# A change to a kernel

A Trainium2 kernel in raw Bass for eight cores. Each change is traced through the code before it is run; then its result is given, and at the end why.

## The inputs

From the reference program:

~~~python
D_MODEL = 2048
BATCH = 1
SEQ = 16384
DEPTH = 2
DEC_BATCH = 8
DEC_SEQ = 32
PAST_LEN = 1024
N_MIXERS = 2
N_CONV_LAYERS = (DEPTH + 1) // 2
N_POOL_LAYERS = DEPTH // 2
CONV_WIDTH = 3
CONV_HIST = CONV_WIDTH - 1
POOL_WINDOWS = (2, 4, 8, 16)
POOL_GROUPS = len(POOL_WINDOWS)
POOL_GC = D_MODEL // POOL_GROUPS
POOL_HIST = max(POOL_WINDOWS) - 1
D_FF = 4 * D_MODEL
EPS = 1e-6
def setup_inputs(seed: int = 0) -> dict:
    key = jax.random.key(seed)
    ks = jax.random.split(key, 16)
    f32 = jnp.float32
    D = D_MODEL
    return {
        "x_prompt": jax.random.normal(ks[0], (BATCH, SEQ, D), f32),
        "x_sample": jax.random.normal(ks[1], (DEC_BATCH, DEC_SEQ, D), f32),
        "cache_conv": jax.random.normal(ks[2], (N_CONV_LAYERS, DEC_BATCH, CONV_HIST, D), f32),
        "cache_pool": jax.random.normal(ks[3], (N_POOL_LAYERS, DEC_BATCH, POOL_HIST, D), f32),
        "mix_norm": 1.0 + 0.02 * jax.random.normal(ks[4], (DEPTH, D), f32),
        "ffn_norm": 1.0 + 0.02 * jax.random.normal(ks[5], (DEPTH, D), f32),
        "conv_w_in": jax.random.normal(ks[6], (N_CONV_LAYERS, D, 3 * D), f32) * D ** -0.5,
        "conv_w": jax.random.normal(ks[7], (N_CONV_LAYERS, CONV_WIDTH, D), f32) * CONV_WIDTH ** -0.5,
        "conv_w_out": jax.random.normal(ks[8], (N_CONV_LAYERS, D, D), f32) * D ** -0.5,
        "pool_w": jax.random.normal(ks[9], (N_POOL_LAYERS, POOL_GROUPS, POOL_GC, POOL_GC), f32) * POOL_GC ** -0.5,
        "pool_scale": 1.0 + 0.02 * jax.random.normal(ks[10], (N_POOL_LAYERS, D), f32),
        "ffn_w1": jax.random.normal(ks[11], (DEPTH, D, D_FF), f32) * D ** -0.5,
        "ffn_w2": jax.random.normal(ks[12], (DEPTH, D_FF, D), f32) * D_FF ** -0.5,
        "final_norm": 1.0 + 0.02 * jax.random.normal(ks[13], (D,), f32),
    }
~~~

## The kernel

This version passes the check below.

~~~python
import numpy as np
from contextlib import ExitStack
import concourse.bass as bass
import concourse.mybir as mybir
from concourse.bass_utils import run_bass_kernel_spmd
F32 = mybir.dt.float32
BF16 = mybir.dt.bfloat16
AF = mybir.ActivationFunctionType
ALU = mybir.AluOpType
D, DFF, NPC, NS = 2048, 8192, 2048, 32
NCORES = 8
KC, HG, NG, PGC = D // 128, 8, DFF // 1024, D // 512
CONV_HIST, POOL_HIST = 2, 15
HALO = CONV_HIST + POOL_HIST
EPS = 1e-6
WINDOWS = (2, 4, 8, 16)
P, T, W = 3, 700, 350
NB, NMAIN, NSQ, NRT, NQ, NXS = 8, 6, 8, 3, 3, 6
ZLAG = 4
NSLAB = 160
G_MIX0, G_MIX1, G_FFN0, G_FFN1, G_FIN, PSCALE, TAP = 0, 1, 2, 3, 4, 5, 6
NVEC = 9
GAIN = (G_MIX0, G_FFN0, G_MIX1, G_FFN1, G_FIN)
LASTP = HALO + NPC - 2 * T
SEGS = [[(0, T)], [(0, T)], [(0, LASTP), (LASTP, T - LASTP)]]
SAMP0 = LASTP
UW = T + 4
QH = 16 + POOL_HIST
QW = 2 * QH + W
SW = QW
NSTATE = 2 * HALO
def pieces(p, s):
    c0, c1 = s * W, (s + 1) * W
    return [(max(c0, a), min(c1, a + n) - max(c0, a), k)
            for k, (a, n) in enumerate(SEGS[p]) if a < c1 and c0 < a + n]
def make_items():
    out, due = [], []
    count = 0
    def put(item):
        out.append(item)
    def tile(item):
        nonlocal count
        put(item)
        count += 1
        while due and due[0][0] <= count:
            put(due.pop(0)[1])
    def later(lag, *new):
        for item in new:
            due.append((count + lag, item))
        due.sort(key=lambda d: d[0])
    def flush(i, s):
        for d in [d for d in due if d[1][0] in ("ss", "rc") and d[1][2:4] == (i, s)]:
            due.remove(d)
            put(d[1])
    def summed(p, i, s, m, lag):
        later(lag, ("ss", p, i, s, m))
        if m == KC - 1:
            later(lag + 2, ("rc", p, i, s))
    for s in range(2):
        for m in range(KC):
            put(("z0", 0, m, s))
            put(("ss", 0, 0, s, m))
        put(("rc", 0, 0, s))
    for p in range(P):
        n = 0
        for mp in range(KC // 2):
            for kind in (1, 2, 0):
                for s in range(2):
                    for j in range(2):
                        tile(("in", p, mp, kind, s, j))
                        n += 1
                        if p > 0 and n == 4:
                            flush(4, 1)
                        if p > 0 and 4 < n <= 4 + KC:
                            put(("fin", p - 1, n - 5, 1))
        for blk in range(2):
            for s in range(2):
                for m in range(8 * blk, 8 * blk + 8):
                    tile(("wo", p, m, s))
                    summed(p, 1, s, m, 3)
        for l in range(2):
            i = 2 * l + 1
            if l == 1:
                flush(3, 0)
            else:
                flush(1, 0)
            for n in range(2 * HG):
                tile(("h", p, l, n // HG, n % HG, 0))
                if l == 1 and n == 1:
                    flush(2, 1)
                for k in range(KC):
                    if l == 1 and n == 1 + 15 * k // KC:
                        tile(("pw", p, k, 1))
                        if k >= ZLAG:
                            summed(p, 3, 1, k - ZLAG, 3)
            if l == 1:
                put(("pwend", p, 1))
                for m in range(KC - ZLAG, KC):
                    summed(p, 3, 1, m, 3)
            flush(i, 1)
            for n in range(2 * HG):
                tile(("h", p, l, n // HG, n % HG, 1))
            for g in range(2, NG):
                for m in range(KC):
                    for s in range(2):
                        tile(("f", p, l, g - 2, m, s))
                for q in range(4):
                    for s in range(2):
                        for j in range(2):
                            tile(("h", p, l, g, 2 * q + j, s))
            norm = 2 if l == 0 else 4
            pools = {7 + 5 * k // 4: k for k in range(KC)} if l == 0 else {}
            for s in range(2):
                for n in range(2 * KC):
                    g, m = NG - 2 + n // KC, n % KC
                    tile(("f", p, l, g, m, s))
                    if g == NG - 1:
                        summed(p, norm, s, m, 6 if norm == 4 and s == 0 else 3)
                    if s == 0 and l == 1 and p < P - 1 and n < KC:
                        for b in range(2):
                            put(("z0", p + 1, n, b))
                            summed(p + 1, 0, b, n, 3)
                    if s == 1 and n in pools:
                        k = pools[n]
                        tile(("pw", p, k, 0))
                        if p == P - 1:
                            tile(("ph", p, k, 0))
                        if k >= ZLAG:
                            summed(p, 3, 0, k - ZLAG, 3)
                    if s == 1 and l == 1 and n >= 8 and n % 3 != 2:
                        k = (n - 8) - (n - 8 + 2) // 3
                        if k < KC:
                            put(("fin", p, k, 0))
                    if s == 1 and l == 0 and n == 28:
                        put(("pwend", p, 0))
                        for m in range(KC - ZLAG, KC):
                            summed(p, 3, 0, m, 3)
    flush(4, 1)
    for m in range(KC):
        put(("fin", P - 1, m, 1))
    return out
def slab_of(item):
    k = item[0]
    if k == "in":
        _, p, mp, kind, s, j = item
        return p * NSLAB + 3 * mp + (1, 2, 0).index(kind), j
    if k == "wo":
        _, p, m, s = item
        return p * NSLAB + 24 + m // 2, m % 2
    if k in ("h", "f"):
        _, p, l, g, a, s = item
        at = (8 * g - 4 if g > 1 else 4 * g) if k == "h" else (8 * g + 8 if g < NG - 2 else 4 * g + 32)
        n = p * NSLAB + 32 + 64 * l + at
        return (n + a // 2, a % 2) if k == "h" else (n + a // 4, a % 4)
    return None
ITEMS = make_items()
SLAB_LAST = {slab_of(it)[0]: it for it in ITEMS if slab_of(it)}
class Engine:
    def __init__(self, e):
        self.e, self.seen = e, {}
    def wait_ge(self, sem, value):
        if self.e is not None and self.seen.get(sem.name, 0) < value:
            self.seen[sem.name] = value
            self.e.wait_ge(sem, value)
class Skip:
    def __getattr__(self, name):
        return lambda *a, **k: self
def build_program():
    nc = bass.Bass("TRN2", target_bir_lowering=False)
    def dram(name, shape, kind="ExternalInput"):
        return nc.dram_tensor(name, shape, F32, kind=kind).ap()
    xin = dram("xin", [P, 128, KC, T])
    cvec = dram("cvec", [128, NVEC * KC])
    posv_d = dram("posv", [128, POOL_HIST])
    hist_d = dram("hist", [128, KC, HALO])
    w_all = dram("w_all", [NSLAB, 128, 4096])
    w_pool = dram("w_pool", [4, 128, 2048])
    y_out = dram("y_out", [P, 128, KC, T], kind="ExternalOutput")
    state_out = dram("state_out", [128, KC, NSTATE], kind="ExternalOutput")
    with ExitStack() as es:
        def sb(name, shape, dt):
            return es.enter_context(nc.sbuf_tensor(name, shape, dt))
        def semaphore(name):
            return es.enter_context(nc.semaphore(name))
        x = sb("x", [128, KC, T], F32)
        z = sb("z", [128, KC, T], BF16)
        scr = sb("scr", [128, 2 * HG, T], BF16)
        slabs = [sb(f"slab{i}", [128, 4096], BF16) for i in range(NB)]
        pslab = [sb(f"pslab{i}", [128, PGC, 512], BF16) for i in range(2)]
        mix = sb("mix", [128, 6 * UW], F32)
        cs, ub, cv = ([mix[:, (2 * a + j) * UW:(2 * a + j + 1) * UW] for j in range(2)] for a in range(3))
        xs = [mix[:, i * UW:i * UW + T] for i in range(NXS)]
        qb = [mix[:, i * QW:(i + 1) * QW] for i in range(NQ)]
        sm = [mix[:, NQ * QW + i * SW:NQ * QW + (i + 1) * SW] for i in range(2)]
        r0, r0sq, r = sb("r0", [128, T], F32), sb("r0sq", [128, T], F32), sb("r", [128, T], F32)
        rs = [sb(f"rs{s}", [128, W], F32) for s in range(2)]
        sq = [sb(f"sq{i}", [128, W], BF16) for i in range(NSQ)]
        rt = [sb(f"rt{i}", [128, W], F32) for i in range(NRT)]
        cvs = sb("cvs", [128, NVEC * KC], F32)
        ones = sb("ones", [128, 128], BF16)
        posv = sb("posv_sb", [128, POOL_HIST], F32)
        tab = sb("tab", [128, 4, POOL_HIST], F32)
        hist = sb("hist_sb", [128, KC, HALO], F32)
        zhb = sb("zhb", [128, KC, POOL_HIST], BF16)
        ut = sb("ut", [128, KC, CONV_HIST], F32)
        qt = sb("qt", [128, KC, POOL_HIST], F32)
        qh = sb("qh", [128, KC, POOL_HIST], F32)
        st = sb("st", [128, KC, NSTATE], F32)
        ps = es.enter_context(nc.psum_tensor("ps", [128, 8, 512], F32))
        mm_done = semaphore("mm_done")
        act_done = semaphore("act_done")
        dve_done = semaphore("dve_done")
        pool_done = semaphore("pool_done")
        const_in = semaphore("const_in")
        slab_full = [semaphore(f"slab_full{i}") for i in range(NB)]
        pslab_full = [semaphore(f"pslab_full{i}") for i in range(2)]
        x_in = [semaphore(f"x_in{i}") for i in range(8)]
        xs_in = [semaphore(f"xs_in{i}") for i in range(NXS)]
        y_sent = [semaphore(f"y_sent{s}") for s in range(2)]
        state_sent = semaphore("state_sent")
        at = {}
        bank = {}
        slot = {}
        def gv(i, m):
            return cvs[:, i * KC + m:i * KC + m + 1]
        def cols(s):
            return slice(s * W, (s + 1) * W)
        def source(p, m):
            return x[:, m, :] if p == 0 else xs[m % NXS]
        def source_in(p, m, s):
            if p == 0:
                return x_in[4 * s + m // 4], 16
            i = m % NXS
            return xs_in[i], 16 * ((p - 1) * -(-(KC - i) // NXS) + m // NXS + 1)
        def pslab_no(p, m, s):
            return 8 * p + 4 * s + m // PGC
        def q_pieces(p, s):
            got, o = [], 0
            for c, n, k in pieces(p, s):
                got.append((c, n, k, o + QH))
                o += QH + n
            return got
        def tensor(eng, e):
            done = n = 0
            users = {}
            def tick(inst, *names):
                nonlocal done
                inst.then_inc(mm_done, 1)
                done += 1
                for name in names:
                    at[name] = (mm_done, done)
            def tile(item):
                nonlocal n
                b = n % NMAIN
                if b in users:
                    eng.wait_ge(*at.get(("out",) + users[b], (dve_done, 0)))
                users[b], bank[item] = item, b
                n += 1
                return b
            def dense(item, view, j, rhs, nk, s):
                b = tile(item)
                for k in range(nk):
                    inst = e.matmul(ps[:, b, :W], view[:, k, j * 128:(j + 1) * 128], rhs[:, k, cols(s)],
                                    start=k == 0, stop=k == nk - 1)
                tick(inst, ("mm",) + item)
            eng.wait_ge(*at.get(("consts",), (dve_done, 0)))
            for it in ITEMS:
                kind, p = it[0], it[1]
                if kind in ("in", "wo", "h", "f"):
                    sl, j = slab_of(it)
                    s = it[4] if kind == "in" else it[-1]
                    eng.wait_ge(slab_full[sl % NB], 16 * (sl // NB + 1))
                if kind == "in":
                    eng.wait_ge(*at.get(("z0", p, KC - 1, s), (dve_done, 0)))
                    dense(it, slabs[sl % NB][:, :].rearrange("p (k n) -> p k n", k=KC), j, z, KC, s)
                elif kind == "wo":
                    eng.wait_ge(*at.get(("y", p, KC - 1, s), (dve_done, 0)))
                    dense(it, slabs[sl % NB][:, :].rearrange("p (k n) -> p k n", k=KC), j, scr, KC, s)
                elif kind == "h":
                    eng.wait_ge(*at.get(("z", p, 2 * it[2] + 1, KC - 1, s), (act_done, 0)))
                    dense(it, slabs[sl % NB][:, :].rearrange("p (k n) -> p k n", k=KC), j, z, KC, s)
                elif kind == "f":
                    l, g = it[2], it[3]
                    eng.wait_ge(*at.get(("h", p, l, g, HG - 1, s), (act_done, 0)))
                    dense(it, slabs[sl % NB][:, :].rearrange("p (k n) -> p k n", k=HG), j,
                          scr[:, (g % 2) * HG:(g % 2 + 1) * HG, :], HG, s)
                elif kind == "pw":
                    _, p, m, s = it
                    v, g = pslab_no(p, m, s), m // PGC
                    eng.wait_ge(pslab_full[v % 2], 16 * (v // 2 + 1))
                    eng.wait_ge(*at.get(("z", p, 2, 4 * g + 3, s), (act_done, 0)))
                    dense(it, pslab[v % 2], m % PGC, z[:, g * PGC:(g + 1) * PGC, :], PGC, s)
                elif kind == "ph":
                    _, p, m, s = it
                    v, g = pslab_no(p, m, s), m // PGC
                    b = tile(it)
                    for k in range(PGC):
                        inst = e.matmul(ps[:, b, :POOL_HIST], pslab[v % 2][:, k, (m % PGC) * 128:(m % PGC + 1) * 128],
                                        zhb[:, g * PGC + k, :], start=k == 0, stop=k == PGC - 1)
                    tick(inst, ("mm",) + it)
                elif kind == "ss":
                    _, p, i, s, m = it
                    if m == 0:
                        if ("ss", s) in users:
                            eng.wait_ge(*at.get(("rs",) + users["ss", s], (act_done, 0)))
                        users["ss", s] = (p, i, s)
                    eng.wait_ge(*at.get(("sq", p, i, m, s), (act_done, 0)))
                    tick(e.matmul(ps[:, 6 + s, :W], ones[:, :], sq[slot.get((p, i, m, s), 0)][:, :],
                                  start=m == 0, stop=m == KC - 1), ("ss", p, i, s, m))
        def scalar(eng, e):
            done = nsq = nq = 0
            squared = {}
            held = {}
            def tick(inst, *names):
                nonlocal done
                inst.then_inc(act_done, 1)
                done += 1
                for name in names:
                    at[name] = (act_done, done)
            def square(p, i, m, s, src):
                nonlocal nsq
                b = nsq % NSQ
                if b in squared:
                    eng.wait_ge(*at.get(("ss",) + squared[b], (mm_done, 0)))
                squared[b], slot[p, i, m, s] = (p, i, s, m), b
                nsq += 1
                tick(e.activation(out=sq[b][:, :], in_=src, func=AF.Square), ("sq", p, i, m, s))
            def next_norm(p, i, m, s):
                eng.wait_ge(*at.get(("x", p, i, m, s), (dve_done, 0)))
                if i < 4:
                    read = {1: ("in", p, KC // 2 - 1, 0, s, 1), 2: ("h", p, 0, NG - 1, HG - 1, s),
                            3: ("ph" if p == P - 1 and s == 0 else "pw", p, m // PGC * PGC + 3, s)}[i]
                    eng.wait_ge(*at.get(("mm",) + read, (mm_done, 0)))
                    tick(e.activation(out=z[:, m, cols(s)], in_=x[:, m, cols(s)], func=AF.Copy, scale=gv(GAIN[i], m)),
                         ("z", p, i, m, s))
                square(p, i, m, s, x[:, m, cols(s)])
            eng.wait_ge(const_in, 48)
            for it in ITEMS:
                kind, p = it[0], it[1]
                if kind == "z0":
                    _, p, m, s = it
                    eng.wait_ge(*source_in(p, m, s))
                    square(p, 0, m, s, source(p, m)[:, cols(s)])
                elif kind == "in" and it[3] == 2 and it[4] == 1:
                    _, p, mp, _, _, j = it
                    m, u = 2 * mp + j, ub[j]
                    eng.wait_ge(*at.get(("z0", p, KC - 1, 1), (dve_done, 0)))
                    eng.wait_ge(*at.get(("taps", p, mp - 1, j), (dve_done, 0)))
                    eng.wait_ge(*at.get(("consts",), (dve_done, 0)))
                    for k, (a, n) in enumerate(SEGS[p]):
                        tick(e.activation(out=u[:, a + 2 * k:a + 2 * k + 2], func=AF.Copy,
                                          in_=ut[:, m, :] if k == 0 else hist[:, m, 0:CONV_HIST]), ("u hist", p, m))
                    eng.wait_ge(*at.get(("u", p, mp, j, 1), (dve_done, 0)))
                    eng.wait_ge(*at.get(("y", p, m - 2, 1), (dve_done, 0)))
                    for k, (a, n) in enumerate(SEGS[p]):
                        o = a + 2 * (k + 1)
                        tick(e.activation(out=cv[j][:, a:a + n], in_=u[:, o:o + n], func=AF.Copy, scale=gv(TAP + 2, m)),
                             ("tap", p, mp, j))
                    end = SEGS[p][0][1]
                    eng.wait_ge(*at.get(("u hist", p, m), (act_done, 0)))
                    tick(e.activation(out=ut[:, m, :], in_=u[:, end:end + 2], func=AF.Copy), ("u read", p, mp, j))
                    if p == P - 1:
                        e.activation(out=st[:, m, 0:2], in_=u[:, end:end + 2], func=AF.Copy)
                        tick(e.activation(out=st[:, m, 2:4], in_=u[:, SAMP0 + NS + 2:SAMP0 + NS + 4], func=AF.Copy),
                             ("u read", p, mp, j))
                elif kind == "wo":
                    next_norm(p, 1, it[2], it[3])
                elif kind == "h":
                    _, p, l, g, hc, s = it
                    if g >= 2:
                        eng.wait_ge(*at.get(("mm", "f", p, l, g - 2, KC - 1, s), (mm_done, 0)))
                    elif l == 1:
                        eng.wait_ge(*at.get(("mm", "f", p, 0, NG - 2 + g, KC - 1, s), (mm_done, 0)))
                    else:
                        eng.wait_ge(*at.get(("mm", "wo", p, KC - 1, s), (mm_done, 0)))
                    eng.wait_ge(*at.get(("rt",) + it, (dve_done, 0)))
                    tick(e.activation(out=scr[:, (g % 2) * HG + hc, cols(s)], in_=rt[slot.get(it, 0)][:, :],
                                      func=AF.Square), it)
                elif kind == "f" and it[3] == NG - 1:
                    next_norm(p, 2 + 2 * it[2], it[4], it[5])
                elif kind == "pw":
                    _, p, m, s = it
                    b = slot.get(it, 0)
                    q = qb[b]
                    eng.wait_ge(*at.get(("y", p, KC - 1, 1), (dve_done, 0)))
                    if b in held and held[b][1] == p:
                        eng.wait_ge(*at.get(("x", p, 3) + held[b][2:], (dve_done, 0)))
                    held[b] = it
                    for c, n, k, o in q_pieces(p, s):
                        tick(e.activation(out=q[:, o - POOL_HIST:o], in_=qt[:, m, :] if k == 0 else qh[:, m, :],
                                          func=AF.Copy), ("q hist",) + it)
                    eng.wait_ge(*at.get(("q",) + it, (dve_done, 0)))
                    eng.wait_ge(*at.get(("q hist",) + it, (act_done, 0)))
                    c, n, k, o = q_pieces(p, s)[0]
                    tick(e.activation(out=qt[:, m, :], in_=q[:, o + n - POOL_HIST:o + n], func=AF.Copy),
                         ("q tail",) + it)
                    if m >= ZLAG:
                        next_norm(p, 3, m - ZLAG, s)
                elif kind == "pwend":
                    for m in range(KC - ZLAG, KC):
                        next_norm(p, 3, m, it[2])
                elif kind == "ph":
                    _, p, m, s = it
                    eng.wait_ge(*at.get(("mm",) + it, (mm_done, 0)))
                    tick(e.activation(out=qh[:, m, :], in_=ps[:, bank[it], :POOL_HIST], func=AF.Copy,
                                      scale=gv(PSCALE, m)), ("out",) + it)
                elif kind == "ss" and it[4] == KC - 1:
                    _, p, i, s, m = it
                    eng.wait_ge(*at.get(it, (mm_done, 0)))
                    if ("rs", s) in held:
                        eng.wait_ge(*at.get(("r",) + held["rs", s], (dve_done, 0)))
                    held["rs", s] = (p, i, s)
                    tick(e.activation(out=rs[s][:, :], in_=ps[:, 6 + s, :W], func=AF.Sqrt, scale=1.0 / D, bias=EPS),
                         ("rs", p, i, s))
        def vector(eng, e):
            done = nrt = nq = 0
            squared, pooled = {}, {}
            def tick(inst, *names):
                nonlocal done
                inst.then_inc(dve_done, 1)
                done += 1
                for name in names:
                    at[name] = (dve_done, done)
            def add_to_x(it, i, m, s):
                eng.wait_ge(*at.get(("mm",) + it, (mm_done, 0)))
                eng.wait_ge(dve_done, summed.get((m, s), 0))
                tick(e.tensor_tensor(out=x[:, m, cols(s)], in0=ps[:, bank[it], :W], in1=x[:, m, cols(s)], op=ALU.add),
                     ("x", it[1], i, m, s), ("out",) + it)
                summed[m, s] = done
            def taps(p, mp, j):
                m = 2 * mp + j
                eng.wait_ge(*at.get(("tap", p, mp, j), (act_done, 0)))
                for t in (1, 0):
                    for k, (a, n) in enumerate(SEGS[p]):
                        o = a + 2 * k + t
                        tick(e.scalar_tensor_tensor(out=cv[j][:, a:a + n], in0=ub[j][:, o:o + n], scalar=gv(TAP + t, m),
                                                    in1=cv[j][:, a:a + n], op0=ALU.mult, op1=ALU.add),
                             ("taps", p, mp, j))
                    eng.wait_ge(dve_done, done)
            def pool_end(p, m, s):
                b = pooled[m]
                eng.wait_ge(*at.get(("less", p, m, s), (pool_done, 0)))
                eng.wait_ge(dve_done, sums_done[m])
                for c, n, k, o in q_pieces(p, s):
                    tick(e.scalar_tensor_tensor(out=x[:, m, c:c + n], in0=sm[b][:, o:o + n], scalar=1.0 / WINDOWS[m // PGC],
                                                in1=x[:, m, c:c + n], op0=ALU.mult, op1=ALU.add), ("x", p, 3, m, s))
                summed[m, s] = done
            summed, sums_done = {}, {}
            tick(e.memset(ones[:, :], 1.0))
            tick(e.memset(ut[:, :, :], 0.0))
            tick(e.memset(qt[:, :, :], 0.0))
            eng.wait_ge(const_in, 48)
            tick(e.tensor_copy(out=zhb[:, :, :], in_=hist[:, :, CONV_HIST:]))
            for g, w in enumerate(WINDOWS):
                tick(e.tensor_scalar(out=tab[:, g, :], in0=posv[:, :], scalar1=float(w), scalar2=1.0 / w,
                                     op0=ALU.min, op1=ALU.mult))
            eng.wait_ge(dve_done, done)
            tick(e.reciprocal(out=tab[:, :, :], in_=tab[:, :, :]), ("consts",))
            for it in ITEMS:
                kind, p = it[0], it[1]
                if kind == "z0":
                    _, p, m, s = it
                    eng.wait_ge(*source_in(p, m, s))
                    eng.wait_ge(*at.get(("mm", "h", p - 1, 1, NG - 1, HG - 1, s), (mm_done, 0)))
                    tick(e.tensor_scalar(out=z[:, m, cols(s)], in0=source(p, m)[:, cols(s)], scalar1=gv(G_MIX0, m),
                                         scalar2=None, op0=ALU.mult), it)
                elif kind == "rc":
                    _, p, i, s = it
                    to = r0 if i == 0 else r
                    eng.wait_ge(*at.get(("rs", p, i, s), (act_done, 0)))
                    if i == 0:
                        eng.wait_ge(*at.get(("cvr", p - 1, KC // 2 - 1, 1), (pool_done, 0)))
                    tick(e.reciprocal(out=to[:, cols(s)], in_=rs[s][:, :]), ("r", p, i, s))
                    eng.wait_ge(dve_done, done)
                    if i == 0:
                        tick(e.tensor_tensor(out=r0sq[:, cols(s)], in0=r0[:, cols(s)], in1=r0[:, cols(s)], op=ALU.mult))
                        eng.wait_ge(dve_done, done)
                elif kind == "in":
                    _, p, mp, kd, s, j = it
                    b, m = bank.get(it, 0), 2 * mp + j
                    if kd == 0 and s == 0 and j == 0:
                        taps(p, mp, 1)
                    eng.wait_ge(*at.get(("mm",) + it, (mm_done, 0)))
                    if kd == 1:
                        eng.wait_ge(*at.get(("sq", p, 0, KC - 1, 1), (act_done, 0)))
                        tick(e.tensor_tensor(out=cs[j][:, cols(s)], in0=ps[:, b, :W], in1=r0sq[:, cols(s)], op=ALU.mult),
                             ("out",) + it, ("c", p, mp, s, j))
                    elif kd == 2:
                        eng.wait_ge(*at.get(("c", p, mp, s, j), (dve_done, 0)))
                        eng.wait_ge(*at.get(("u read", p, mp - 1, j), (act_done, 0)))
                        for c, n, k in pieces(p, s):
                            o = c + 2 * (k + 1)
                            tick(e.tensor_tensor(out=ub[j][:, o:o + n], in0=cs[j][:, c:c + n],
                                                 in1=ps[:, b, c - s * W:c - s * W + n], op=ALU.mult),
                                 ("out",) + it, ("u", p, mp, j, s))
                        if s == 1 and j == 1:
                            taps(p, mp, 0)
                    else:
                        eng.wait_ge(*at.get(("cvr", p, mp, j), (pool_done, 0)))
                        eng.wait_ge(*at.get(("mm", "f", p - 1, 1, NG - 1, KC - 1, 1), (mm_done, 0)))
                        tick(e.tensor_tensor(out=scr[:, m, cols(s)], in0=ps[:, b, :W], in1=cv[j][:, cols(s)], op=ALU.mult),
                             ("out",) + it, ("y", p, m, s))
                elif kind == "wo":
                    _, p, m, s = it
                    eng.wait_ge(x_in[4 * s + m // 4], 16 * (p + 1))
                    add_to_x(it, 1, m, s)
                elif kind == "h":
                    _, p, l, g, hc, s = it
                    b = nrt % NRT
                    eng.wait_ge(*at.get(("mm",) + it, (mm_done, 0)))
                    if b in squared:
                        eng.wait_ge(*at.get(squared[b], (act_done, 0)))
                    squared[b], slot[it] = it, b
                    nrt += 1
                    eng.wait_ge(*at.get(("r", p, 2 * l + 1, s), (dve_done, 0)))
                    tick(e.scalar_tensor_tensor(out=rt[b][:, :], in0=ps[:, bank.get(it, 0), :W], scalar=0.0, in1=r[:, cols(s)],
                                                op0=ALU.max, op1=ALU.mult), ("rt",) + it, ("out",) + it)
                elif kind == "f":
                    _, p, l, g, m, s = it
                    add_to_x(it, (2 + 2 * l) if g == NG - 1 else ("part", l, g), m, s)
                elif kind == "pw":
                    _, p, m, s = it
                    b, g = nq % NQ, m // PGC
                    w, q, sums = WINDOWS[g], qb[b], sm[nq % 2]
                    slot[it], pooled[m] = b, nq % 2
                    parts = q_pieces(p, s)
                    if nq % (2 * KC) >= NQ:
                        before = nq - NQ
                        before = ("pw", before // (2 * KC), before % KC, before // KC % 2)
                        eng.wait_ge(*at.get(("less",) + before[1:], (pool_done, 0)))
                        eng.wait_ge(*at.get(("q tail",) + before, (act_done, 0)))
                    nq += 1
                    if m < NQ:
                        eng.wait_ge(*at.get(("y", p, KC - 1, 1), (dve_done, 0)))
                        for c, n, k, o in parts:
                            tick(e.memset(q[:, o - QH:o - POOL_HIST], 0.0))
                    eng.wait_ge(*at.get(("r", p, 2, s), (dve_done, 0)))
                    if p == P - 1 and s == 1:
                        for to, c in ((2 * CONV_HIST, SAMP0), (2 * CONV_HIST + POOL_HIST, SAMP0 + NS)):
                            tick(e.scalar_tensor_tensor(out=st[:, m, to:to + POOL_HIST], in0=x[:, m, c - POOL_HIST:c],
                                                        scalar=gv(G_MIX1, m), in1=r[:, c - POOL_HIST:c],
                                                        op0=ALU.mult, op1=ALU.mult), ("pool state", m))
                    eng.wait_ge(*at.get(("mm",) + it, (mm_done, 0)))
                    for c, n, k, o in parts:
                        tick(e.scalar_tensor_tensor(out=q[:, o:o + n], in0=ps[:, bank.get(it, 0), c - s * W:c - s * W + n],
                                                    scalar=gv(PSCALE, m), in1=r[:, c:c + n], op0=ALU.mult, op1=ALU.mult),
                             ("out",) + it, ("q",) + it)
                    eng.wait_ge(*at.get(("q hist",) + it, (act_done, 0)))
                    eng.wait_ge(dve_done, done)
                    end = parts[-1][3] + parts[-1][1]
                    if g == 0:
                        tick(e.tensor_tensor(out=sums[:, QH:end], in0=q[:, QH:end], in1=q[:, QH - 1:end - 1], op=ALU.add))
                    else:
                        for c, n, k, o in parts:
                            a = o - POOL_HIST
                            tick(e.tensor_tensor_scan(out=sums[:, a:o + n], data0=q[:, a:o + n], data1=q[:, a - w:o + n - w],
                                                      initial=0.0, op0=ALU.add, op1=ALU.subtract))
                    if p == 0 and s == 0:
                        a = QH + HALO
                        eng.wait_ge(dve_done, done)
                        tick(e.tensor_tensor(out=sums[:, a:a + POOL_HIST], in0=sums[:, a:a + POOL_HIST], in1=tab[:, g, :],
                                             op=ALU.mult))
                    sums_done[m] = done
                    if m > 0:
                        pool_end(p, m - 1, s)
                elif kind == "pwend":
                    pool_end(p, KC - 1, it[2])
                elif kind == "fin":
                    _, p, m, s = it
                    eng.wait_ge(*at.get(("r", p, 4, s), (dve_done, 0)))
                    tick(e.scalar_tensor_tensor(out=x[:, m, cols(s)], in0=x[:, m, cols(s)], scalar=gv(G_FIN, m),
                                                in1=r[:, cols(s)], op0=ALU.mult, op1=ALU.mult), it)
        def gpsimd(eng, e):
            done = 0
            def tick(inst, *names):
                nonlocal done
                inst.then_inc(pool_done, 1)
                done += 1
                for name in names:
                    at[name] = (pool_done, done)
            def load(n):
                e.dma_start(out=slabs[n % NB][:, :], in_=w_all[n % NSLAB]).then_inc(slab_full[n % NB], 16)
            def load_pool(v):
                e.dma_start(out=pslab[v % 2][:, :, :], in_=w_pool[v % 4].rearrange("p (k n) -> p k n", k=PGC)).then_inc(
                    pslab_full[v % 2], 16)
            def scale(p, mp, j):
                eng.wait_ge(*at.get(("taps", p, mp, j), (dve_done, 0)))
                eng.wait_ge(*at.get(("r", p, 0, 1), (dve_done, 0)))
                tick(e.tensor_tensor(out=cv[j][:, 0:T], in0=cv[j][:, 0:T], in1=r0[:, :], op=ALU.mult), ("cvr", p, mp, j))
            for n in range(NB):
                load(n)
            for it in ITEMS:
                kind, p = it[0], it[1]
                if kind in ("in", "wo", "h", "f"):
                    n = slab_of(it)[0]
                    if it == SLAB_LAST[n] and n + NB < P * NSLAB:
                        eng.wait_ge(*at.get(("mm",) + it, (mm_done, 0)))
                        load(n + NB)
                if kind == "in" and it[3:] == (2, 1, 1):
                    scale(p, it[2], 0)
                elif kind == "in" and it[3:] == (0, 0, 0):
                    scale(p, it[2], 1)
                elif kind == "h" and it[2:] == (0, 2, 0, 0):
                    for v in range(2):
                        if p > 0:
                            eng.wait_ge(*at.get(("mm", "pw", p - 1, 4 * v + 11, 1), (mm_done, 0)))
                        load_pool(8 * p + v)
                elif kind == "pw":
                    _, p, m, s = it
                    v = pslab_no(p, m, s)
                    eng.wait_ge(*at.get(("q",) + it, (dve_done, 0)))
                    for c, n, k, o in q_pieces(p, s):
                        tick(e.tensor_tensor(out=x[:, m, c:c + n], in0=x[:, m, c:c + n], in1=qb[slot.get(it, 0)][:, o:o + n],
                                             op=ALU.subtract), ("less", p, m, s))
                    if m % PGC == PGC - 1 and v % 8 < 6 and not (p == P - 1 and s == 0):
                        load_pool(v + 2)
                elif kind == "ph":
                    _, p, m, s = it
                    v = pslab_no(p, m, s)
                    if m % PGC == PGC - 1 and v % 8 < 6:
                        eng.wait_ge(*at.get(("mm",) + it, (mm_done, 0)))
                        load_pool(v + 2)
        def sync(eng, e):
            e.dma_start(out=cvs[:, :], in_=cvec).then_inc(const_in, 16)
            e.dma_start(out=posv[:, :], in_=posv_d).then_inc(const_in, 16)
            e.dma_start(out=hist[:, :, :], in_=hist_d).then_inc(const_in, 16)
            def load_x(p, s):
                for q in range(4):
                    e.dma_start(out=x[:, 4 * q:4 * q + 4, cols(s)], in_=xin[p][:, 4 * q:4 * q + 4, cols(s)]).then_inc(
                        x_in[4 * s + q], 16)
            for s in range(2):
                load_x(0, s)
            for p in range(P):
                if p < P - 1:
                    eng.wait_ge(*at.get(("x", p, 3, KC - 1, 1), (dve_done, 0)))
                    eng.wait_ge(*at.get(("q tail", "pw", p, KC - 1, 1), (act_done, 0)))
                    for m in range(KC):
                        if m >= NXS:
                            eng.wait_ge(*at.get(("z0", p + 1, m - NXS, 1), (dve_done, 0)))
                            eng.wait_ge(*at.get(("sq", p + 1, 0, m - NXS, 1), (act_done, 0)))
                        e.dma_start(out=xs[m % NXS], in_=xin[p + 1][:, m, :]).then_inc(xs_in[m % NXS], 16)
                for s in range(2):
                    for q in range(4):
                        eng.wait_ge(*at.get(("fin", p, 4 * q + 3, s), (dve_done, 0)))
                        e.dma_start(out=y_out[p][:, 4 * q:4 * q + 4, cols(s)], in_=x[:, 4 * q:4 * q + 4, cols(s)]).then_inc(
                            y_sent[s], 16)
                if p < P - 1:
                    for s in range(2):
                        eng.wait_ge(y_sent[s], 64 * (p + 1))
                        load_x(p + 1, s)
            eng.wait_ge(*at.get(("u read", P - 1, KC // 2 - 1, 1), (act_done, 0)))
            eng.wait_ge(*at.get(("pool state", KC - 1), (dve_done, 0)))
            e.dma_start(out=state_out, in_=st[:, :, :]).then_inc(state_sent, 16)
            eng.wait_ge(state_sent, 16)
            for s in range(2):
                eng.wait_ge(y_sent[s], 64 * P)
        for _ in range(2):
            for program in (tensor, scalar, vector, gpsimd, sync):
                program(Engine(None), Skip())
        with nc.Block() as block:
            @block.tensor
            def _(e):
                tensor(Engine(e), e)
            @block.scalar
            def _(e):
                scalar(Engine(e), e)
            @block.vector
            def _(e):
                vector(Engine(e), e)
            @block.gpsimd
            def _(e):
                gpsimd(Engine(e), e)
            @block.sync
            def _(e):
                sync(Engine(e), e)
    return nc
def slab_weights(w_in, w_out, w1, w2):
    got = np.empty((NSLAB, 128, 4096), np.float32)
    def put(n, w):
        k = w.shape[0] // 128
        got[n] = w.reshape(k, 128, w.shape[1]).transpose(1, 0, 2).reshape(128, 4096)
    for it in ITEMS:
        if it[1] > 0 or slab_of(it) is None:
            continue
        n, j = slab_of(it)
        if j > 0 or it[-1 if it[0] != "in" else 4] > 0:
            continue
        if it[0] == "in":
            c = it[3] * D + it[2] * 256
            put(n, w_in[:, c:c + 256])
        elif it[0] == "wo":
            put(n, w_out[:, it[2] * 128:it[2] * 128 + 256])
        elif it[0] == "h":
            c = it[3] * 1024 + it[4] * 128
            put(n, w1[it[2]][:, c:c + 256])
        else:
            put(n, w2[it[2]][it[3] * 1024:(it[3] + 1) * 1024, it[4] * 128:it[4] * 128 + 512])
    return got
def host_inputs(core, x_prompt, x_sample, cache_conv, cache_pool, mix_norm, ffn_norm, conv_w,
                pool_scale, final_norm, w_all, w_pool):
    s0 = core * NPC
    frames = np.zeros((P * T, D), np.float32)
    lo = max(s0 - HALO, 0)
    frames[lo - (s0 - HALO):HALO + NPC] = x_prompt[0][lo:s0 + NPC]
    frames[HALO + NPC:HALO + NPC + NS] = x_sample[core]
    xin = frames.reshape(P, T, KC, 128).transpose(0, 3, 2, 1)
    vecs = [mix_norm[0], mix_norm[1], ffn_norm[0], ffn_norm[1], final_norm, pool_scale[0],
            conv_w[0, 0], conv_w[0, 1], conv_w[0, 2]]
    cvec = np.concatenate([v.reshape(KC, 128).T for v in vecs], axis=1)
    posv = np.broadcast_to((s0 + 1 + np.arange(POOL_HIST)).astype(np.float32)[None, :], (128, POOL_HIST))
    hist = np.concatenate([cache_conv[0, core], cache_pool[0, core]], axis=0).reshape(HALO, KC, 128).transpose(2, 1, 0)
    return {
        "xin": np.ascontiguousarray(xin),
        "cvec": np.ascontiguousarray(cvec, dtype=np.float32),
        "posv": np.ascontiguousarray(posv),
        "hist": np.ascontiguousarray(hist),
        "w_all": w_all,
        "w_pool": w_pool,
    }
_NC_CACHE = {}
def kernel(x_prompt, x_sample, cache_conv, cache_pool, mix_norm, ffn_norm, conv_w_in, conv_w, conv_w_out,
           pool_w, pool_scale, ffn_w1, ffn_w2, final_norm):
    if "nc" not in _NC_CACHE:
        _NC_CACHE["nc"] = build_program()
    def f32(a):
        return np.asarray(a, dtype=np.float32)
    w_all = slab_weights(f32(conv_w_in)[0], f32(conv_w_out)[0], f32(ffn_w1), f32(ffn_w2))
    w_pool = np.ascontiguousarray(f32(pool_w)[0].reshape(4, PGC, 128, 512).transpose(0, 2, 1, 3).reshape(4, 128, 2048))
    in_maps = [host_inputs(core, f32(x_prompt), f32(x_sample), f32(cache_conv), f32(cache_pool), f32(mix_norm),
                           f32(ffn_norm), f32(conv_w), f32(pool_scale), f32(final_norm), w_all, w_pool)
               for core in range(NCORES)]
    res = run_bass_kernel_spmd(_NC_CACHE["nc"], in_maps, core_ids=list(range(NCORES)))
    ys = [o["y_out"].transpose(0, 3, 2, 1).reshape(P * T, D) for o in res.results]
    states = [o["state_out"].transpose(2, 1, 0).reshape(NSTATE, D) for o in res.results]
    y_prompt = np.concatenate([y[HALO:HALO + NPC] for y in ys], axis=0)[None]
    y_sample = np.stack([y[HALO + NPC:HALO + NPC + NS] for y in ys], axis=0)
    conv_p = states[-1][0:2][None, None]
    conv_s = np.stack([a[2:4] for a in states], axis=0)[None]
    pool_p = states[-1][4:19][None, None]
    pool_s = np.stack([a[19:34] for a in states], axis=0)[None]
    return tuple(np.ascontiguousarray(a) for a in (y_prompt, y_sample, conv_p, pool_p, conv_s, pool_s))
~~~

## The check

Each version is built for the chip and then run in the instruction-level simulator with its race detector on. The run must end, and the outputs must be finite and agree with the reference within bounds. A version can fail by a data race, a semaphore race, a deadlock, NaN or inf, wrong values, a read of memory that it has not written, or a refusal by the build. The simulator fills memory that was never written with NaN and refuses most reads of bytes that still belong to an earlier tile. The race detector takes semaphore waits and drains, with what follows from them, as order. Queue order serves between TensorE's matmuls and transposes, except in the row-tile case below; on another engine it does not order a compute instruction's write after an earlier compute instruction's read, whatever the distance. It also counts as data races, when nothing orders them, two engines on one PSUM bank and 32-partition quadrant, reads included; two matmuls from different row tiles of one tiling mode into one bank and quadrant; and two Pool instructions in which different Q7 cores both read or both write the same 16 partitions, the cores being counted from each operand's start partition. A wait on an engine's compute instruction covers its earlier compute instructions. Most reads of SBUF or PSUM bytes last written under another tensor's name are refused, padding included.

## Change 1, to the kernel above

~~~diff
--- before.py
+++ after.py
@@ -89,14 +89,14 @@
                 if l == 1 and n == 1:
                     flush(2, 1)
                 for k in range(KC):
-                    if l == 1 and n == 1 + 15 * k // KC:
+                    if l == 1 and n == 1 + 13 * k // KC:
                         tile(("pw", p, k, 1))
                         if k >= ZLAG:
                             summed(p, 3, 1, k - ZLAG, 3)
-            if l == 1:
-                put(("pwend", p, 1))
-                for m in range(KC - ZLAG, KC):
-                    summed(p, 3, 1, m, 3)
+                if l == 1 and n == 14:
+                    put(("pwend", p, 1))
+                    for m in range(KC - ZLAG, KC):
+                        summed(p, 3, 1, m, 3)
             flush(i, 1)
             for n in range(2 * HG):
                 tile(("h", p, l, n // HG, n % HG, 1))
@@ -109,32 +109,37 @@
                         for j in range(2):
                             tile(("h", p, l, g, 2 * q + j, s))
             norm = 2 if l == 0 else 4
-            pools = {7 + 5 * k // 4: k for k in range(KC)} if l == 0 else {}
             for s in range(2):
-                for n in range(2 * KC):
-                    g, m = NG - 2 + n // KC, n % KC
-                    tile(("f", p, l, g, m, s))
-                    if g == NG - 1:
-                        summed(p, norm, s, m, 6 if norm == 4 and s == 0 else 3)
-                    if s == 0 and l == 1 and p < P - 1 and n < KC:
-                        for b in range(2):
-                            put(("z0", p + 1, n, b))
-                            summed(p + 1, 0, b, n, 3)
-                    if s == 1 and n in pools:
-                        k = pools[n]
-                        tile(("pw", p, k, 0))
-                        if p == P - 1:
-                            tile(("ph", p, k, 0))
-                        if k >= ZLAG:
-                            summed(p, 3, 0, k - ZLAG, 3)
-                    if s == 1 and l == 1 and n >= 8 and n % 3 != 2:
-                        k = (n - 8) - (n - 8 + 2) // 3
-                        if k < KC:
-                            put(("fin", p, k, 0))
-                    if s == 1 and l == 0 and n == 28:
-                        put(("pwend", p, 0))
-                        for m in range(KC - ZLAG, KC):
-                            summed(p, 3, 0, m, 3)
+                if (l, s) == (1, 0):
+                    for n in range(2 * KC):
+                        g, m = NG - 2 + n // KC, n % KC
+                        tile(("f", p, l, g, m, s))
+                        if g == NG - 1:
+                            summed(p, 4, s, m, 6)
+                        elif p < P - 1:
+                            for b in range(2):
+                                put(("z0", p + 1, n, b))
+                                summed(p + 1, 0, b, n, 3)
+                    continue
+                for m in range(KC):
+                    tile(("ff", p, l, NG - 1, m, s))
+                    summed(p, norm, s, m, 2)
+                    if s == 1 and l == 0:
+                        for k in range(KC):
+                            if m == 2 + 13 * k // KC:
+                                tile(("pw", p, k, 0))
+                                if p == P - 1:
+                                    tile(("ph", p, k, 0))
+                                if k >= ZLAG:
+                                    summed(p, 3, 0, k - ZLAG, 3)
+                        if m == KC - 1:
+                            put(("pwend", p, 0))
+                            for k in range(KC - ZLAG, KC):
+                                summed(p, 3, 0, k, 3)
+                    if s == 1 and l == 1 and m >= 3:
+                        for k in range(KC):
+                            if m == 3 + 12 * k // KC:
+                                put(("fin", p, k, 0))
     flush(4, 1)
     for m in range(KC):
         put(("fin", P - 1, m, 1))
@@ -147,14 +152,16 @@
     if k == "wo":
         _, p, m, s = item
         return p * NSLAB + 24 + m // 2, m % 2
-    if k in ("h", "f"):
+    if k in ("h", "f", "ff"):
         _, p, l, g, a, s = item
+        k = k[0]
         at = (8 * g - 4 if g > 1 else 4 * g) if k == "h" else (8 * g + 8 if g < NG - 2 else 4 * g + 32)
         n = p * NSLAB + 32 + 64 * l + at
         return (n + a // 2, a % 2) if k == "h" else (n + a // 4, a % 4)
     return None
 ITEMS = make_items()
 SLAB_LAST = {slab_of(it)[0]: it for it in ITEMS if slab_of(it)}
+SLAB_LAST.update({slab_of(it)[0] - 4: it for it in ITEMS if it[0] == "ff"})
 class Engine:
     def __init__(self, e):
         self.e, self.seen = e, {}
@@ -266,7 +273,7 @@
             eng.wait_ge(*at.get(("consts",), (dve_done, 0)))
             for it in ITEMS:
                 kind, p = it[0], it[1]
-                if kind in ("in", "wo", "h", "f"):
+                if kind in ("in", "wo", "h", "f", "ff"):
                     sl, j = slab_of(it)
                     s = it[4] if kind == "in" else it[-1]
                     eng.wait_ge(slab_full[sl % NB], 16 * (sl // NB + 1))
@@ -284,6 +291,18 @@
                     eng.wait_ge(*at.get(("h", p, l, g, HG - 1, s), (act_done, 0)))
                     dense(it, slabs[sl % NB][:, :].rearrange("p (k n) -> p k n", k=HG), j,
                           scr[:, (g % 2) * HG:(g % 2 + 1) * HG, :], HG, s)
+                elif kind == "ff":
+                    _, p, l, _, m, s = it
+                    b = tile(it)
+                    for g in (NG - 2, NG - 1):
+                        n = sl - 4 * (NG - 1 - g)
+                        eng.wait_ge(slab_full[n % NB], 16 * (n // NB + 1))
+                        eng.wait_ge(*at.get(("h", p, l, g, HG - 1, s), (act_done, 0)))
+                        for k in range(HG):
+                            inst = e.matmul(ps[:, b, :W], slabs[n % NB][:, k * 512 + j * 128:k * 512 + (j + 1) * 128],
+                                            scr[:, (g % 2) * HG + k, cols(s)],
+                                            start=(g, k) == (NG - 2, 0), stop=(g, k) == (NG - 1, HG - 1))
+                    tick(inst, ("mm",) + it)
                 elif kind == "pw":
                     _, p, m, s = it
                     v, g = pslab_no(p, m, s), m // PGC
@@ -370,13 +389,13 @@
                     if g >= 2:
                         eng.wait_ge(*at.get(("mm", "f", p, l, g - 2, KC - 1, s), (mm_done, 0)))
                     elif l == 1:
-                        eng.wait_ge(*at.get(("mm", "f", p, 0, NG - 2 + g, KC - 1, s), (mm_done, 0)))
+                        eng.wait_ge(*at.get(("mm", "ff", p, 0, NG - 1, KC - 1, s), (mm_done, 0)))
                     else:
                         eng.wait_ge(*at.get(("mm", "wo", p, KC - 1, s), (mm_done, 0)))
                     eng.wait_ge(*at.get(("rt",) + it, (dve_done, 0)))
                     tick(e.activation(out=scr[:, (g % 2) * HG + hc, cols(s)], in_=rt[slot.get(it, 0)][:, :],
                                       func=AF.Square), it)
-                elif kind == "f" and it[3] == NG - 1:
+                elif kind == "ff" or kind == "f" and it[3] == NG - 1:
                     next_norm(p, 2 + 2 * it[2], it[4], it[5])
                 elif kind == "pw":
                     _, p, m, s = it
@@ -497,7 +516,7 @@
                             taps(p, mp, 0)
                     else:
                         eng.wait_ge(*at.get(("cvr", p, mp, j), (pool_done, 0)))
-                        eng.wait_ge(*at.get(("mm", "f", p - 1, 1, NG - 1, KC - 1, 1), (mm_done, 0)))
+                        eng.wait_ge(*at.get(("mm", "ff", p - 1, 1, NG - 1, KC - 1, 1), (mm_done, 0)))
                         tick(e.tensor_tensor(out=scr[:, m, cols(s)], in0=ps[:, b, :W], in1=cv[j][:, cols(s)], op=ALU.mult),
                              ("out",) + it, ("y", p, m, s))
                 elif kind == "wo":
@@ -515,7 +534,7 @@
                     eng.wait_ge(*at.get(("r", p, 2 * l + 1, s), (dve_done, 0)))
                     tick(e.scalar_tensor_tensor(out=rt[b][:, :], in0=ps[:, bank.get(it, 0), :W], scalar=0.0, in1=r[:, cols(s)],
                                                 op0=ALU.max, op1=ALU.mult), ("rt",) + it, ("out",) + it)
-                elif kind == "f":
+                elif kind in ("f", "ff"):
                     _, p, l, g, m, s = it
                     add_to_x(it, (2 + 2 * l) if g == NG - 1 else ("part", l, g), m, s)
                 elif kind == "pw":
@@ -591,11 +610,11 @@
                 load(n)
             for it in ITEMS:
                 kind, p = it[0], it[1]
-                if kind in ("in", "wo", "h", "f"):
-                    n = slab_of(it)[0]
-                    if it == SLAB_LAST[n] and n + NB < P * NSLAB:
-                        eng.wait_ge(*at.get(("mm",) + it, (mm_done, 0)))
-                        load(n + NB)
+                if kind in ("in", "wo", "h", "f", "ff"):
+                    for n in (slab_of(it)[0] - 4, slab_of(it)[0]):
+                        if it == SLAB_LAST.get(n) and n + NB < P * NSLAB:
+                            eng.wait_ge(*at.get(("mm",) + it, (mm_done, 0)))
+                            load(n + NB)
                 if kind == "in" and it[3:] == (2, 1, 1):
                     scale(p, it[2], 0)
                 elif kind == "in" and it[3:] == (0, 0, 0):
@@ -694,7 +713,8 @@
             c = it[3] * 1024 + it[4] * 128
             put(n, w1[it[2]][:, c:c + 256])
         else:
-            put(n, w2[it[2]][it[3] * 1024:(it[3] + 1) * 1024, it[4] * 128:it[4] * 128 + 512])
+            for g in (NG - 2, NG - 1) if it[0] == "ff" else (it[3],):
+                put(n - 4 * (it[3] - g), w2[it[2]][g * 1024:(g + 1) * 1024, it[4] * 128:it[4] * 128 + 512])
     return got
 def host_inputs(core, x_prompt, x_sample, cache_conv, cache_pool, mix_norm, ffn_norm, conv_w,
                 pool_scale, final_norm, w_all, w_pool):
~~~

### Trace

1. Hunks in order.
 - Layer-1 `pw` schedule for half 1: `1 + 13 * k // KC`, with `pwend` moved inside the `h` loop at `n == 14`.
 - Tail of each layer: the `pools` table goes. New `ff` items fuse groups 6 and 7 in one PSUM bank, except at (l, s) = (1, 0), which keeps `f`. `summed` uses lag 2 for `ff`; `pw` s=0 goes at `m == 2 + 13 * k // KC`, `fin` s=0 at `m == 3 + 12 * k // KC`.
 - `slab_of` and `SLAB_LAST`: `ff` owns slab n and n-4.
 - Tensor: slab wait for `ff`, and 16 matmuls into one of banks 0-5.
 - Scalar: the scr wait of layer-1 `h`, and `next_norm` on `ff`.
 - Vector: the y wait on `ff`; `add_to_x` on `ff`.
 - Pool: two slab reloads at the last `ff` on a slab pair.
 - Host: w2 packing for both groups.

2. Slabs. Is everything an `ff` needs resident? Group 6 sits at offset 56 + a//4 and group 7 at 60 + a//4. The bases 32, 64l and 160p are multiples of 8, so the slots are 0-3 and 4-7, all eight distinct. Before the tail, f5 holds 48-51 and h7 holds 52-55; their last uses load 56-63. For an `ff` with m=0, sl=60, n=56 then 60, and the waits `16 * (n // NB + 1)` name exactly those loads. `SLAB_LAST` for 56 is overwritten by the last `ff` on it (s=1, m=3), so Pool loads 64 and 68 only after that matmul. In layer 1, the f s=0 entry for 56 is likewise replaced by the s=1 `ff`. The line `SLAB_LAST.update(...)` closes this.

3. Fused accumulation. `start` is true only at (6, 0), `stop` only at (7, 7); there are 350 fp32 columns in one bank. `tile(it)` waits for the bank's earlier `out`. The `ss` matmuls use banks 6 and 7, and no other tile's matmul is issued between these 16, so no other `start` clears this group's bits. The Trainium skill's PSUM page limits the clearing to one bank and the quadrants written. The group is sound.

4. scr reuse. Layer-1 `h` with g=0 or 1 waits on `("mm", "ff", p, 0, NG - 1, KC - 1, s)`, and `ff` s items read both halves of scr. The skill's TensorE page says matmuls complete in program order, so the last one covers both groups. The y write in the next block waits on the layer-1 `ff` s=1 m=15, issued after the s=0 `f` items. Both close.

5. Host packing. At l=0 the s=0 `ff` with j=0 writes n-4 with group 6 and n with group 7. At l=1, `ff` has only s=1 and is skipped, while the s=0 `f` items write 56-63. Every slab is filled.

6. Does `rc` of norm 2, half 0, come before the first `pw` of half 0? Vector's `pw` contains `eng.wait_ge(*at.get(("r", p, 2, s), (dve_done, 0)))`, and that tick is made by vector itself at item `("rc", p, 2, 0)`. So the item order decides.
 - `tile` does `put(item)`, then `count += 1`, then releases due items.
 - Let the count after `ff` s=0 m=15 be C. `summed(p, 2, 0, 15, 2)` queues `ss` at C+2 and, through `later(lag + 2, ...)`, `rc` at C+4.
 - s=1, m=0 gives C+1, m=1 gives C+2 (the `ss` m=15 item goes out), and m=2 gives C+3.
 - At m=2, the test `m == 2 + 13 * k // KC` holds for k=0 (and k=1, as 13//16 = 0). `tile(("pw", p, 0, 0))` first puts the `pw`, then makes the count C+4, and only then releases `rc`.

 The list therefore reads ..., ff(m=2), ss, pw(k=0), rc(2, 0).

7. Is there another route by which `rc` could precede it? `flush` is called for (1, 0), (3, 0), (2, 1), (4, 1) and (i, 1), never for (2, 0) before this point. The next block's `z0` puts are in the l=1 branch only. In the old text the first pool slot was n=7 with lag 3, so `rc` at C+5 came earlier. Nothing covers the new order.

8. What the machine does at p=0. The two dry passes fill `at[("r", 0, 2, 0)]` with a dve_done value reached only at the later `rc`. In the real pass, vector reaches `pw` k=0 and issues a wait for that value. `Engine.wait_ge` skips a wait only if a value that large was already waited for, and vector has waited only for smaller dve_done values. Only vector's own ticks increment dve_done, and its queue is in order (the skill's TensorE page calls ScalarE and VectorE strict FIFO). The reciprocal stands behind the wait, so the wait is never met. Scalar then stops on `("q",) + it` and Pool on the same. Tensor stops once its banks are not released.

9. The same question for `fin`, half 0, in layer 1. After `f` s=0 m=15, lag 6 queues `rc` of norm 4 at C+8. `ff` s=1 m=3 makes the count C+4 and `put(("fin", p, 0, 0))` follows, before `rc`. `fin` waits on `("r", p, 4, s)`, so this is a second self-wait. It is met later than the first.

10. Half 1 in layer 1: `flush(2, 1)` at n=1 runs before the `pw` k=0 of that n, so `r` for half 1 precedes it. k=15 falls at n=13 and `pwend` at n=14, so the last pool item precedes it. This spot is in order.

11. Races before the hang point. In block 0, work up to the layer-0 tail is unchanged in order. The s=0 `ff` items read scr after the `h` waits and add to x after the mm wait plus the `summed` wait in `add_to_x`. z for norm 2 is written after `("mm", "h", p, 0, NG - 1, HG - 1, s)`. No unordered access appears there.

12. Weighing: the self-wait of vector at the first `pw` of half 0 in block 0 is certain on every schedule, and it comes before the `fin` self-wait. The forecast is a hang: vector waits for a reciprocal queued behind its own wait, and the other engines stall behind it.

Verdict before the run: it deadlocks (chance of passing: 3 in 100).

### Result

The version deadlocked.

~~~text
DeadlockException: Deadlock detected!
simulate(): machine quiescent with 5 timeline(s) still parked — deadlock:
  Core 0: DVE waits for an instruction of its own.
  Core 0: DVE is stuck at I-40540 (EventSemaphore, just before kernel.py:564): dve_done (Sem102) is 547 and must be >= 551. DVE I-40542 (TensorScalarPtr, kernel.py:564) would add 1, but comes 2 instructions after this wait, on the same engine; 2778 more instructions would add to it.
  Core 0: PL is stuck at I-47798 (EventSemaphore, just before kernel.py:632): dve_done (Sem102) is 547 and must be >= 548. DVE I-40542 (TensorScalarPtr, kernel.py:564) would add 1, but comes 2 instructions after I-40540, where DVE is stuck; 2778 more instructions would add to it.
  Core 0: PE is stuck at I-6740 (EventSemaphore, just before kernel.py:270): dve_done (Sem102) is 547 and must be >= 548. DVE I-40542 (TensorScalarPtr, kernel.py:564) would add 1, but comes 2 instructions after I-40540, where DVE is stuck; 2778 more instructions would add to it.
  Core 0: SP is stuck at I-48857 (EventSemaphore, just before kernel.py:660): dve_done (Sem102) is 547 and must be >= 695. DVE I-40542 (TensorScalarPtr, kernel.py:564) would add 1, but comes 2 instructions after I-40540, where DVE is stuck; 2778 more instructions would add to it.
  Core 0: ACT is stuck at I-35918 (EventSemaphore, just before kernel.py:414): dve_done (Sem102) is 547 and must be >= 548. DVE I-40542 (TensorScalarPtr, kernel.py:564) would add 1, but comes 2 instructions after I-40540, where DVE is stuck; 2778 more instructions would add to it.
~~~

## Trying a fix

Steps 6, 8 and 9 found this. DVE at 547 waits for 551: the first `pw` would make 548, 549 and 550, and `rc` 551. PL, PE and ACT need its 548. Each half-0 consumer must start after its `rc`; later slots keep the lags.

~~~diff
--- before.py
+++ after.py
@@ -127,5 +127,5 @@
                     if s == 1 and l == 0:
                         for k in range(KC):
-                            if m == 2 + 13 * k // KC:
+                            if m == 3 + 12 * k // KC:
                                 tile(("pw", p, k, 0))
                                 if p == P - 1:
@@ -137,7 +137,7 @@
                             for k in range(KC - ZLAG, KC):
                                 summed(p, 3, 0, k, 3)
-                    if s == 1 and l == 1 and m >= 3:
+                    if s == 1 and l == 1 and m >= 7:
                         for k in range(KC):
-                            if m == 3 + 12 * k // KC:
+                            if m == 7 + 9 * k // KC:
                                 put(("fin", p, k, 0))
     flush(4, 1)
~~~

At m=3 the `ff` tile makes the count C+4 and releases `rc` of norm 2 before `pw` k=0; k=15 stays at m=14, before `pwend`. In layer 1, m=7 makes C+8 and releases `rc` of norm 4 before the first `fin`; k=15 lands at m=15. No item is lost and no lag changes. The remaining risk is a fault in the fused tail or the next block that the hang hid; slab reloads and `scr` reuse recount cleanly. Chance of passing: 90 in 100.

The patched version passed the check.

The run confirms that both moved schedules pass together; neither hunk ran alone, and the patched version was not run on a chip. The patch cures the fault: the item list again puts each `rc` before its consumer. It starts the first half-0 `pw` one `ff` later and the first half-0 `fin` four later, packing both tighter. `n = sl - 4 * (NG - 1 - g)` still overwrites the counter of `tile` and deserves its own name.

## Why change 1 failed

An engine that waits for its own later instruction never goes on, so in a generated schedule the item order decides. The rule comes from the code: `tile` puts its item before it raises the count and releases what is due, and Vector's `pw` and `fin` wait on `r` ticks that Vector itself makes at `rc`.

Before the change, lag 3 and a first pool slot at n=7 protected the half-0 `pw`. The half-0 `fin` was protected too: the test `n % 3 != 2` leaves out n=8, so `fin` k=0 stood at n=9, where the `f` tile makes the count C+10, past `rc` at C+8.

A chip would hang too: nothing else increments dve_done.

The trace in hindsight. The forecast was right, and by the real cause. Steps 6 and 8 decided it: `rc` at C+4 against `pw` put at C+3, then the self-wait.

The result settles the self-wait, and the stalls of scalar, Pool and tensor that step 8 predicted. Step 9's second self-wait, at `fin` (C+4 against `rc` at C+8), was not reached, as the first came earlier.

Steps 1 and 3 passed over one thing: `n = sl - 4 * (NG - 1 - g)` in `tensor` overwrites the `n` that `tile` counts with. After each `ff` the next bank choice restarts from its slab number. That is safe, because `users[b]` still guards each bank, but it narrows the rotation, and the patched version keeps it.

To carry over. When a change shortens lags or moves items in a generated schedule, count the exact release point of each deferred producer against the first consumer on the same engine, including whether the consumer is put before the count that releases the producer.
